# A change to a kernel

A Trainium2 kernel in Tile. Each change is traced through the code before it is run; then its result is given, and at the end why.

## The inputs

From the reference program:

~~~python
D_MODEL = 1024
BATCH = 1
SEQ = 256
DEPTH = 1
HEAD_DIM = 64
SWA_Q_HEADS = 8
SWA_KV_HEADS = 2
SWA_GROUP = SWA_Q_HEADS // SWA_KV_HEADS
WINDOW = 128
FOX_HEADS = 4
MLA_HEADS = 4
MLA_Q_RANK = 256
MLA_KV_RANK = 128
MLA_NOPE_DIM = 64
MLA_ROPE_DIM = 32
MLA_V_DIM = 64
ROPE_THETA = 10000.0
REL_BUCKETS = 32
REL_MAX_DIST = 128
D_FF = 2816
CONV_WIDTH = 3
Q_BLOCK = 128
EPS = 1e-6
NEG_INF = -1e30
SWA_WIDTH = SWA_Q_HEADS * HEAD_DIM
FOX_WIDTH = FOX_HEADS * HEAD_DIM
MLA_WIDTH = MLA_HEADS * MLA_V_DIM
MIX_WIDTH = SWA_WIDTH + FOX_WIDTH + MLA_WIDTH
SWA_COLS = (SWA_Q_HEADS + 2 * SWA_KV_HEADS) * HEAD_DIM
FOX_COLS = 3 * FOX_HEADS * HEAD_DIM + FOX_HEADS
MLA_COLS = MLA_Q_RANK + MLA_KV_RANK + MLA_ROPE_DIM
IN_COLS = SWA_COLS + FOX_COLS + MLA_COLS
MLA_QK_DIM = MLA_NOPE_DIM + MLA_ROPE_DIM
GLA_HEADS = 4
GLA_DK = 64
GLA_DV = 128
GLA_KEY_W = GLA_HEADS * GLA_DK
GLA_VAL_W = GLA_HEADS * GLA_DV
GLA_GATE_RANK = 16
GLA_GATE_NORMALIZER = 16.0
GLA_CHUNK = 64
def setup_inputs(seed=0):
    out = dict(first_inputs(seed))
    for name, value in second_inputs(seed + 1).items():
        if name != "x":
            out[name + "_2"] = value
    return out
def setup_inputs(seed=0):
    import zlib
    import numpy as np
    out = dict(_drawn_inputs(seed))
    spreads = {}
    factors = {'swa_sinks': 3.383,
     'b_alpha_2': 4.084,
     'gla_norm_g_2': 3.243,
     'pool_scale_2': 3.422,
     'b_router_group_2': 17.685,
     'b_router_expert_2': 27.131,
     'norm2_g_2': 2.881}
    for name, (base, spread) in spreads.items():
        noise = np.random.default_rng([zlib.crc32(name.encode()), seed]).standard_normal(out[name].shape)
        drawn = base * np.exp(spread * noise) if base else spread * noise
        out[name] = __import__('jax').numpy.asarray(drawn.astype(out[name].dtype))
    for name, factor in factors.items():
        out[name] = (out[name] * factor).astype(out[name].dtype)
    return out
~~~

## The kernel

This version passes the check below. Parts that the changes do not touch are left out, as marked.

~~~python
from contextlib import ExitStack, nullcontext
import numpy as np
import concourse.bass as bass
import concourse.tile as tile
from concourse import mybir
from concourse._compat import with_exitstack
F32 = mybir.dt.float32
F32R = mybir.dt.float32r
BF16 = mybir.dt.bfloat16
I32 = mybir.dt.int32
ACTF = mybir.ActivationFunctionType
ALU = mybir.AluOpType
# ... lines 13 to 18 left out
def constants():
# ... lines 20 to 34 left out
    oh = np.zeros((32, 384), f)
    ng = np.full((8, 384), NEG, f)
    for col in range(128, 256):
        oh[bucket[255 - col], col] = 1
        ng[:, col] = 0
    c["oh_rel"] = np.ascontiguousarray(np.roll(oh[:, ::-1], -1, 1))
# ... lines 41 to 58 left out
    for g, w in enumerate((2, 4, 8, 16)):
        for tt in range(256):
            lo = max(0, tt - w + 1)
            band[lo:tt + 1, g, tt] = f(1) / f(min(tt + 1, w))
            band[tt, g, tt] -= f(1)
# ... lines 64 to 78 left out
def emit(ctx, tc, I, C, out, dump=None, stop=None):
# ... lines 80 to 101 left out
    def queued():
        return tc.issue_after(line[0].ins) if line[0] else nullcontext()
# ... lines 104 to 119 left out
    def keep_warm(n, first=None):
        if n:
            b = bank()
            if first is not None:
                for _ in range(n):
                    mm(b[:, 0:128], first, first, True, True)
                return
            with tc.issue_after(last_mm[0].ins):
                for _ in range(n):
# ... lines 129 to 131 left out
    def tk(t):
        return slice(t * 128, (t + 1) * 128)
    plan, rings = [], []
    ready = {}
    free = [Slot(ring) for _ in range(NA)]
    def open_ring(st, n, **kw):
        i = len(rings)
        rings.append(i)
        p = st.enter_context(tc.tile_pool(name=f"ring{i}", bufs=n, **kw))
        free.extend(Slot(p) for _ in range(n))
        pump(n)
    def add_load(key, parts, second=(), keep=False):
        plan.append((key, parts, second, keep))
    def pump(n=1):
        rest = []
        for _ in range(n):
# ... lines 148 to 153 left out
            rest.append((key, second))
            while plan and plan[0][0] in ready:
                fill(*plan.pop(0)[:2])
        for r_ in rest:
            fill(*r_)
# ... lines 159 to 165 left out
    def drop(*keys):
        for k in keys:
            free.append(ready.pop(k)[1])
        pump(len(keys))
    turns, own, srcs = [0], [0], [spl, spl, spl, lent]
    def split(views, p=None):
        if p is None:
            p = srcs[turns[0] % len(srcs)]
            turns[0] += 1
        if p is lent:
# ... lines 176 to 179 left out
        else:
            i = own[0] % 3 if p is spl else ""
            own[0] += p is spl
            H, L = [p.tile([128, 1024], F32R, name="w" + q, tag=f"w{q}{i}") for q in "HL"]
        for f_, raw in views:
            hv, lv = f_(H), f_(L)
            act.activation(out=hv, in_=raw, func=ACTF.Copy)
            dve.tensor_tensor(out=lv, in0=raw, in1=hv.bitcast(F32), op=ALU.subtract)
# ... lines 188 to 190 left out
    def split_act(o, src, **kw):
        act.activation(out=o[0], in_=src, func=ACTF.Copy)
        last_low[0] = dve.tensor_tensor(out=o[1], in0=src, in1=o[0].bitcast(F32), op=ALU.subtract)
# ... lines 194 to 203 left out
    def feed(units, side=None, per=1, ahead=3):
        q = []
        n = 0
        for i in range(len(units)):
            while n < len(units) and n <= i + (ahead(i) if callable(ahead) else ahead):
                q.append(units[n][0]())
# ... lines 210 to 212 left out
    def step(side, n=1):
        if side is not None:
            for _ in range(n):
                if next(side, None) is None:
                    return
    def drain(side):
        for _ in side:
            pass
    def rr(*gens):
        gens = list(gens)
        while gens:
            for g_ in list(gens):
                if next(g_, None) is None:
# ... lines 226 to 231 left out
    def then(f):
        return lambda: None, lambda _: f()
# ... lines 234 to 244 left out
    def units_a(key, n, hT, evac, hold=False):
# ... lines 246 to 253 left out
        def mk(i, u):
# ... lines 255 to 259 left out
            def run(HL):
# ... lines 261 to 263 left out
                held.append((i, u, HL))
# ... lines 265 to 270 left out
    def units_rows(keys, aT, ys, tail, spare={}, mid=None, order=()):
        n = 2 * len(keys)
        held = []
        def one(c, t, HL, hfs, last):
            for hf in hfs:
                s_ = slice(hf * 512, (hf + 1) * 512)
                proj_a(ys[t][hf], (HL[0][:, s_], HL[1][:, s_]), aT(c, t), c == 0, last)
        def mk(c):
            def prep():
                HL = split([(lambda t: t[:, :], v3(take(keys[c // 2]), 2, 1024)[:, c % 2, :])],
                           spare.get(c))
# ... lines 282 to 284 left out
            def run(HL):
                one(c, 0, HL, (0, 1), c == n - 1)
                held.append((c, HL))
                if mid and c == n - 1:
                    mid()
                if c < n - tail or c == n - 1:
                    HLs = dict(held)
                    for o_ in c == n - 1 and order or [(c_, (0, 1), c_ == n - 1) for c_, _ in held]:
                        if callable(o_):
                            o_()
                        else:
                            one(o_[0], 1, HLs[o_[0]], o_[1], o_[2])
# ... lines 297 to 299 left out
    last_pow, last_sq, last_v = [None], [None], [None]
# ... lines 301 to 307 left out
    def diag_rows(o, r, n):
        dve.tensor_tensor(out=o, in0=ident[:, None, :].to_broadcast([128, n, 128]),
                          in1=r[:, 0:n, None].to_broadcast([128, n, 128]), op=ALU.mult)
    def rstd_halves(h0, h1, dve_half, by_sqrt=False):
        s = sm.tile([128, 2], F32, name="ssq", tag="ssq")
        j = yp.tile([128, 512], BF16, name="junk", tag="junk")
        act.activation(out=j, in_=h0, func=ACTF.Square, scale=1.0 / 32, accum_out=s[:, 0:1])
# ... lines 315 to 317 left out
        else:
            last_sq[0] = act.activation(out=j, in_=h1, func=ACTF.Square, scale=1.0 / 32, accum_out=s[:, 1:2])
# ... lines 320 to 323 left out
        if by_sqrt:
            act.activation(out=r[:, 1:2], in_=v[:, 0:1], func=ACTF.Sqrt)
            dve.reciprocal(r[:, 2:3], r[:, 1:2])
# ... lines 327 to 347 left out
    def first_norm(t):
        h0, h1 = x[:, t, 0:512], x[:, t, 512:1024]
        r = rstd_halves(h0, h1, t == 0, True)
        for q in range(2):
# ... lines 352 to 356 left out
            for i in range(4):
                k = 4 * q + i
                act.mul(hT[0][:, k, tk(t)], b[:, tk(i)], g_col[:, k:k + 1])
                dve.scalar_tensor_tensor(out=hT[1][:, k, tk(t)], in0=b[:, tk(i)], scalar=g_col[:, k:k + 1],
                                         in1=hT[0][:, k, tk(t)].bitcast(F32), op0=ALU.mult, op1=ALU.subtract)
    def post(y, t, g):
        r = rstd_halves(y[0], y[1], False)
        with tc.issue_after(last_v[0].ins):
# ... lines 365 to 367 left out
        for q in range(2):
            s_ = slice(q * 512, (q + 1) * 512)
            dve.scalar_tensor_tensor(out=x[:, t, s_], in0=y[q], scalar=r[:, 0:1], in1=x[:, t, s_],
# ... lines 371 to 376 left out
    def cload(name, shape, dt=F32, eng=None, p=const):
        t = p.tile(shape, dt, name="c_" + name)
# ... lines 379 to 432 left out
    def branch_loads(j):
        cs = slice(256 * j, 256 * j + 256)
# ... lines 435 to 439 left out
        branch_loads(j)
    wo2 = I["w_out_2"][0].rearrange("(k p) n -> p k n", p=128)
    for i in range(4):
        add_load(("wo2", i), [(lambda t: v3(t, 2, 1024), wo2[:, 2 * i:2 * i + 2, :])])
    pieces = [(slice(512 * h + a, 512 * h + b), h, slice(a, b))
              for h, a, b in ((0, 0, 512), (1, 0, 256), (1, 256, 512))]
    def gate_up_loads(b):
        whole = b != 2
        for nm in ("w_exp_gate_2", "w_exp_up_2"):
            for e in range(4 * b, 4 * b + 4):
                src = I[nm][0, e].rearrange("(p k) f -> p k f", k=8)
                halves = [[(lambda t, k=k: v3(t, 8, 256)[:, k, :], src[:, k, :])]
                          for k in (slice(0, 4), slice(4, 8))]
                if whole:
                    add_load((nm, e), [(lambda t: v3(t, 8, 256), src)], keep=True)
                else:
                    add_load((nm, e), *halves, keep=True)
    def down_loads(b):
        for s_ in [p_[0] for p_ in pieces] if b == 7 else [slice(0, 1024)]:
            for e in range(4 * b, 4 * b + 4):
                src = I["w_exp_down_2"][0, e].rearrange("(p c) n -> p c n", c=2)
                rows = [slice(0, 1), slice(1, 2)] if b == 1 else [slice(0, 2)]
                add_load(("ed", e), *[[(lambda t, c=c, s_=s_: v3(t, 2, 1024)[:, c, s_], src[:, c, s_])] for c in rows],
                         keep=True)
    def expert_loads():
        for b in range(8):
            gate_up_loads(b)
            if b:
                down_loads(b - 1)
        down_loads(7)
    expert_loads()
    pump(NA)
    hT = new_hT(hp)
    keep_warm(0, ones)
    for t in range(2):
        first_norm(t)
        keep_warm(0 if t else 4)
# ... lines 477 to 482 left out
    sx = ap_ctx.enter_context(tc.tile_pool(name="sx", bufs=2))
# ... lines 484 to 497 left out
    def bias_rows():
# ... lines 499 to 503 left out
        for i in range(2):
            d_ = dsc[:]
            dma(br[i], bass.AP(d_.tensor, d_.offset + 1536 * i, [[1, 128], [384, 4], [1, 256]]), pool)
            r_ = br[i][:]
            dve.tensor_copy(out=bias[:, 4 * i:4 * i + 4, :],
                            in_=bass.AP(r_.tensor, r_.offset + 255, [list(r_.ap[0]), [256, 4], [-1, 256]]))
# ... lines 510 to 527 left out
    def vec(name, i):
        c_ = vrow[name] + i
        return vecs[:, c_:c_ + 1]
    qT, kT = at("qT", [128, 4, 256]), at("kT", [128, 2, 256])
    vf, fz = at("vf", [128, 2, 384]), at("fz", [128, 2, 4])
    def k_evac(ps):
        for g in range(2):
            for r in range(2):
                (act.copy if r else dve.tensor_copy)(kT[64 * r:64 * r + 64, g, :], ps[64 * g:64 * g + 64, :])
    def cols_unit(key, i, c, evac):
        return unit_b((key, i), lambda r: v3(r, 8, 256)[:, :, tk(c)], 8, 128, hT, evac, c == 1)
    def vf_evac(t, ps):
        dve.tensor_tensor(out=fz[:, t, :], in0=ps[:, 384:388], in1=fbB, op=ALU.add)
        act.copy(vf[:, t, :], ps[:, 0:384])
    units = (units_a("vf", 388, hT, vf_evac, True)
             + [unit_b(("sk", 0), lambda r: v3(r, 8, 128), 8, 128, hT, k_evac, True)]
             + [cols_unit("sq", c // 2, c % 2, lambda ps, c=c: act.mul(qT[:, c, :], ps, 0.125)) for c in range(4)])
    feed(units[:6] + [then(bias_rows)] + units[6:])
    b = bank()
    pe.transpose(b[:, 0:vr], vt[0:vr, :], ident[0:vr, 0:vr])
    for i in range(2):
        pe.transpose(b[:, 32 + 88 * i:120 + 88 * i], cv[:, i, :], ident[0:88, 0:88])
    dve.tensor_copy(out=vecs[:, 0:vr], in_=b[:, 0:vr])
    dve.tensor_copy(out=convp.rearrange("p c k -> p (c k)"), in_=b[:, 32:32 + 176])
    with tc.issue_after(last_pow[0].ins):
        g_mix = gain_rows(I["group_norm"])
    dump("vf", vf)
# ... lines 555 to 560 stand in the diff
                           bias=nm[:, i:i + 1], accum_out=l[:, i:i + 1])
            if i % 2:
                yield 1
    def transpose_p(P, kt, eng):
        b = bank()
        for i in range(4):
            pe.transpose(b[:, tk(i)], P[:, i, tk(kt)], ident)
        pt = sx.tile([128, 512], F32, name="pt", tag="pt", bufs=5)
        (act.copy if eng else dve.tensor_copy)(pt, b)
        return pt
# ... lines 571 to 577 stand in the diff
        st = sx.tile([128, 1], F32, name="st1", tag="st1", bufs=4)
        j = yp.tile([128, 512], BF16, name="junk", tag="junk")
        act.activation(out=j[:, 0:w], in_=o[:, 0:w], func=ACTF.Square, accum_out=st, scale=float(w ** -0.5))
        yield 1
        rs = rstd(st, 1)
        g_ = g_mix[c0 // 4][:, 128 * (c0 % 4):128 * (c0 % 4) + w]
        dve.scalar_tensor_tensor(out=o[:, 0:w], in0=o[:, 0:w], scalar=rs[:, 0:1], in1=g_, op0=ALU.mult, op1=ALU.mult)
        b = bank()
        for i in range(nh // 2):
            pe.transpose(b[:, tk(i)], o[:, tk(i)], ident)
        split_act([h[:, c0:c0 + nh // 2, tk(n)] for h in mT], v3(b, nh // 2, 128))
        yield 1
    def swa(n):
        nk = 128 * (n + 1)
        per = 512 // nk
        m, l, nm, es = small("m8"), small("l8"), small("nm8"), small("es8")
        Ss = [s_tile(), s_tile()]
        for c0 in range(0, 4, per):
            bv = [v3(b, per, nk) for b in acc2()]
            for i in range(per):
                c = c0 + i
                for par in range(2):
                    r0 = 64 * par
                    mm(bv[par][:, i, :], qT[r0:r0 + 64, c, tk(n)], kT[r0:r0 + 64, c // 2, 0:nk], True, True)
# ... lines 602 to 608 stand in the diff
        dve.scalar_tensor_tensor(out=nm, in0=m, scalar=-1.0, in1=nsink, op0=ALU.mult, op1=ALU.min)
        dve.tensor_tensor(out=es, in0=nm, in1=nsink, op=ALU.subtract)
        act.activation(out=es, in_=es, func=ACTF.Exp)
        for g in range(2):
            yield from exps(Ss[g], nk, nm[:, 4 * g:4 * g + 4], l[:, 4 * g:4 * g + 4])
        dve.tensor_tensor(out=l, in0=l, in1=es, op=ALU.add)
        ob = bank()
        for g in range(2):
            pts = [transpose_p(Ss[g], kt, (g + kt) % 2) for kt in range(n + 1)]
            yield 1
            for i in range(4):
                h = 4 * g + i
                for kt in range(n + 1):
                    mm(ob[:, 64 * h:64 * h + 64], pts[kt][:, tk(i)], vf[:, kt, 64 * g:64 * g + 64], kt == 0, kt == n)
            yield 1
        yield from finish(n, ob, 0, 8, l)
    def causal(n, score, vsl, c0, mask):
        nk = 128 * (n + 1)
        m, l, nm = small("m8"), small("l8"), small("nm8")
        S = s_tile()
        bv = [v3(b, 2, nk) for b in acc2()]
        for i in range(2):
            score([b[:, i, :] for b in bv], i, n, nk)
# ... lines 632 to 638 stand in the diff
        dve.tensor_scalar(out=nm[:, 0:4], in0=m[:, 0:4], scalar1=-1.0, scalar2=None, op0=ALU.mult)
        yield from exps(S, nk, nm, l)
        pts = [transpose_p(S, kt, (n + kt) % 2) for kt in range(n + 1)]
        yield 1
        ob = bank()
        for h in range(4):
            for kt in range(n + 1):
                mm(ob[:, 64 * h:64 * h + 64], pts[kt][:, tk(h)], vsl(kt, h), kt == 0, kt == n)
        yield 1
        yield from finish(n, ob, c0, 4, l)
    cols = cload("cols", [128, 2], p=ab)
    tl = s_tile()
    tri, lf = tl[:, 0:2], tl[:, 2, 0:8].rearrange("p (t h) -> p t h", t=2)
    dma(tri, C["tri"], pool)
    fqT, fkT = at("fqT", [128, 2, 256]), at("fkT", [128, 2, 256])
    lfr, fm = at("lfr", [128, 2, 2, 4], F32R), at("fm", [128, 4, 384])
    def gates():
        az = sx.tile([128, 2, 4], F32, name="az", tag="az", bufs=1)
        act.activation(out=az, in_=fz, func=ACTF.Abs)
        act.activation(out=az, in_=az, func=ACTF.Exp, scale=-1.0)
        act.activation(out=az, in_=az, func=ACTF.Ln, bias=1.0)
        yield 1
        dve.scalar_tensor_tensor(out=lf, in0=fz, scalar=0.0, in1=az, op0=ALU.min, op1=ALU.subtract)
        trr = v3(sx.tile([128, 512], F32R, name="trr", tag="pt", bufs=5), 2, 256)
        act.activation(out=trr, in_=tri, func=ACTF.Copy)
        split_act([lfr[:, i] for i in range(2)], lf)
        for g in range(2):
            b = bank()
            for h in range(2):
                o = 256 * h
                for t in range(2):
                    for i in range(2):
                        mm(b[:, o + 128 * t:o + 256], lfr[:, i, t, 2 * g + h:2 * g + h + 1].to_broadcast([128, 128]),
                           trr[:, t, 128 * t:256], t == 0 and i == 0, t == 1 and i == 1, skip_group_check=True)
            bv, hs = v3(b, 2, 256), slice(2 * g, 2 * g + 2)
            dve.tensor_tensor(out=fm[:, hs, 128:384], in0=cmask[:, None, :].to_broadcast([128, 2, 256]), in1=bv,
                              op=ALU.subtract)
            dve.tensor_tensor(out=fm[:, hs, 0:128], in0=cmask[:, None, 128:256].to_broadcast([128, 2, 128]),
                              in1=bv[:, :, 0:128], op=ALU.subtract)
# ... lines 678 to 707 left out
    def latents(t, c_):
        st = sx.tile([128, 2], F32, name="st", tag="st")
        j = yp.tile([128, 512], BF16, name="junk", tag="junk")
        act.activation(out=j[:, 0:256], in_=c_[:, 0:256], func=ACTF.Square, accum_out=st[:, 0:1], scale=1.0 / 16)
        act.activation(out=j[:, 256:384], in_=c_[:, 256:384], func=ACTF.Square, accum_out=st[:, 1:2],
                       scale=float(128 ** -0.5))
        rs = rstd(st, 2)
        cn = yp.tile([128, 512], F32, name="xs", tag="xs", bufs=2)
        kr = sx.tile([128, 2, 32], F32, name="kr", tag="kr")
        dve.tensor_tensor(out=kr[:, 0, :], in0=c_[:, 384:416], in1=rk[:, t, 0:32], op=ALU.mult)
        dve.tensor_tensor(out=kr[:, 1, 0:16], in0=c_[:, 400:416], in1=rk[:, t, 32:48], op=ALU.mult)
        dve.tensor_tensor(out=kr[:, 1, 16:32], in0=c_[:, 384:400], in1=rk[:, t, 48:64], op=ALU.mult)
        dve.tensor_tensor(out=cn[:, 384:512].rearrange("p (h c) -> p h c", h=4),
                          in0=kr[:, 0, None, :].to_broadcast([128, 4, 32]),
                          in1=kr[:, 1, None, :].to_broadcast([128, 4, 32]), op=ALU.add)
        yield 1
        act.mul(cn[:, 0:256], c_[:, 0:256], rs[:, 0:1])
        dve.tensor_scalar(out=cn[:, 256:384], in0=c_[:, 256:384], scalar1=rs[:, 1:2], scalar2=None, op0=ALU.mult)
# ... lines 726 to 736 left out
    def expand():
# ... lines 738 to 759 left out
        act.copy(vm, v3(b, 2, 256))
# ... lines 761 to 778 left out
    feed([cols_unit("fq", 0, c, lambda ps, c=c: act.mul(fqT[:, c, :], ps, 0.125)) for c in range(2)]
         + [cols_unit("fk", 0, c, lambda ps, c=c: act.copy(fkT[:, c, :], ps)) for c in range(2)], side, 3)
# ... lines 781 to 794 left out
    def first(t):
        with tc.high_priority():
            steps = post(y2[t], t, g_post)
            next(steps)
            if t:
                with tc.issue_after(low[0].ins):
# ... lines 801 to 819 left out
    def later_loads():
        with tc.issue_after(last_pow[0].ins):
# ... lines 822 to 824 left out
    def conv(i, j, ps):
# ... lines 826 to 829 left out
        act.activation(out=u[:, i, :], in_=ps, func=ACTF.Identity,
# ... lines 831 to 835 left out
        if i == 0:
            act.activation(out=u[:, 0, :], in_=u[:, 0, :], func=ACTF.Gelu_apprx_tanh)
# ... lines 838 to 853 left out
    def gv_prep(c):
# ... lines 855 to 857 left out
        gv_hl.append(HL)
# ... lines 859 to 861 left out
    def first_up(jj, i, kh, t, HL):
# ... lines 863 to 868 left out
        if (i, kh) == (1, 1):
            ut = fx.tile([128, 512], F32, name="ut", tag="u", bufs=4)
            (act.copy if jj % 2 else dve.tensor_copy)(ut, first_u[t, jj])
            first_u[t, jj] = ut
    def first_unit(jj, i, kh):
# ... lines 874 to 881 left out
        def run(HL):
            first_up(jj, i, kh, 0, HL)
            pieces1.append((jj, i, kh, HL))
# ... lines 885 to 902 left out
    for j in range(2 * NS, 22):
        units += [up_unit(0, j), up_unit(1, j)]
        if j == 2 * NS:
            units.append(then(lambda: yd.extend([acc2(), acc2()])))
            units += downs[:j - 2]
        elif j > 2:
            units.append(downs[j - 3])
        if j in (14, 15, 18, 19):
            units.append(then(lambda c=(14, 15, 18, 19).index(j): gv_prep(c)))
# ... lines 912 to 916 left out
    free.append(Slot(lent))
# ... lines 918 to 932 left out
    with tc.issue_after(last_low[0].ins):
# ... lines 934 to 936 left out
    v2_ps.append(gv_run(1))
# ... lines 938 to 947 left out
    for t in range(2):
        (act.copy if t else dve.tensor_copy)(v2[:, t, :], v2_ps[t])
    with tc.issue_after(last_pow[0].ins):
# ... lines 951 to 991 left out
    def r_evac(h, ps):
        sg_ = bm1.tile([128, 2, 256], F32, name="mg", tag="mg", bufs=1)[:, 0]
        act.activation(out=sg_, in_=ps, func=ACTF.Sigmoid)
# ... lines 995 to 997 left out
    def gla():
# ... lines 999 to 1004 left out
        act.activation(out=lt, in_=zv, func=ACTF.Abs)
        act.activation(out=lt, in_=lt, func=ACTF.Exp, scale=-1.0)
        act.activation(out=lt, in_=lt, func=ACTF.Ln, bias=1.0)
        yield 1
        dve.scalar_tensor_tensor(out=la, in0=zv, scalar=0.0, in1=lt, op0=ALU.min, op1=ALU.subtract)
# ... lines 1010 to 1017 left out
        ke = bt("ke", [128, 2, 256])
        for c in range(2):
            for n in range(4):
                act.activation(out=ke[:, c, n * 64:(n + 1) * 64], in_=bv[:, c, n * 64:(n + 1) * 64],
                               func=ACTF.Exp, scale=-1.0, bias=bl[:, c, n:n + 1])
        yield 1
        eb = bt("eb", [128, 2, 256])
        act.activation(out=eb, in_=bv, func=ACTF.Exp)
        dve.tensor_tensor(out=ke, in0=ke, in1=kT2, op=ALU.mult)
        enb = bt("enb", [128, 2, 256], tag="t2b")
        act.activation(out=enb, in_=bv, func=ACTF.Exp, scale=-1.0)
        yield 1
        b = bank()
        for t in range(2):
            for c in range(2):
                o = (t * 2 + c) * 128
                pe.transpose(b[:, o:o + 128], ke[:, c, tk(t)], ident)
        kend = bt("kend", [128, 2, 256], tag="t2a")
        act.copy(kend, v3(b, 2, 256))
# ... lines 1037 to 1041 left out
        for n in range(3):
            t, r0 = n // 2, 64 * (n % 2)
            b = bank()
            for h in range(4):
                mm(b[64 * (h % 2):64 * (h % 2) + 64, tk(h // 2)],
                   kend[r0:r0 + 64, t, h * 64:(h + 1) * 64], v2[r0:r0 + 64, t, tk(h)],
                   True, True, skip_group_check=True)
# ... lines 1049 to 1056 left out
            st_.append(S)
# ... lines 1058 to 1060 left out
        for par in range(2):
# ... lines 1062 to 1069 left out
            dve.copy_predicated(out=sc, mask=gmask[:, None, :].to_broadcast([128, 4, 128]), data=v3(b, 4, 128))
            scs.append(sc)
            yield 1
        sq2 = bt("sq2", [128, 2, 2, 256], tag="t4")
        for par in range(2):
# ... lines 1075 to 1086 left out
            act.activation(out=sq2[:, par], in_=v3(ob, 2, 256), func=ACTF.Square)
# ... lines 1088 to 1099 left out
        for c in range(2):
            for h in (2 * c, 2 * c + 1):
                dve.tensor_tensor(out=rT[:, h, :], in0=oT2[:, h % 2, h // 2, :], in1=rT[:, h, :], op=ALU.mult)
            split_act([o_[:, 2 * c:2 * c + 2, :] for o_ in og], rT[:, 2 * c:2 * c + 2, :])
            yield 1
    pm = [bm1.tile([128, 4, 256], F32R, name="pm" + q) for q in "HL"]
    def pooling():
# ... lines 1107 to 1117 left out
        for q in range(2):
# ... lines 1119 to 1122 left out
            for i in range(2):
# ... lines 1124 to 1126 left out
                dve.scalar_tensor_tensor(out=pm[1][:, g, :], in0=ps, scalar=vec("pool_scale_2", g),
                                         in1=pm[0][:, g, :].bitcast(F32), op0=ALU.mult, op1=ALU.subtract)
# ... lines 1129 to 1133 left out
    def gate_unit(i, m):
        def evac(ps):
            act.activation(out=(mix[m] if i else mix_tile(m))[:, i], in_=ps, func=ACTF.Sigmoid)
# ... lines 1137 to 1156 left out
    def router_loads():
# ... lines 1158 to 1176 left out
        T("rk2", [128, 2, 32])
        T("Wt", [128, 2, 32])
        T("cnt_i", [1, 1], I32)
        for n, shape in (("lg", [128, 2, 36]), ("mx", [128, 2, 2]), ("e4", [128, 2, 4]), ("em", [128, 2, 32]),
                         ("ke", [128, 2, 32]), ("m8", [128, 2, 8]), ("k8", [128, 2, 8]), ("ex", [128, 2, 4]),
                         ("sc", [128, 2, 4]), ("cf", [1, 1])):
            G(n, shape)
        mo["A"] = G("A", [128, 32]).bitcast(BF16).rearrange("p (a b) -> p a b", a=2)
# ... lines 1185 to 1200 left out
        pool.tensor_tensor(out=wrt, in0=wrt, in1=gk[:, :, None].to_broadcast([128, 8, 36]), op=ALU.mult)
    work = []
    def steps(n):
        for _ in range(n):
            for g_ in list(work):
                if next(g_, None) is None:
                    work.remove(g_)
    def with_steps(us, n):
        return [(p_, lambda HL, r_=r_: (r_(HL), steps(n))) for p_, r_ in us]
    def finish_gla():
        for _ in rr(*work):
            pass
        b2_ctx.close()
        with tc.issue_after(last_pow[0].ins):
            router_loads()
        open_ring(ctx, 6, side="right", reuse_waits="tile")
        dump("og", og[0].bitcast(F32))
    r_units, p_units = [r_unit(h) for h in range(4)], units_a("pu", 512, hT, lambda t, b: (act.copy if t else dve.tensor_copy)(up[:, t, :], b))
    gates = [gate_unit(i, m) for m in range(8) for i in range(2)]
    units = with_steps([alpha_unit()], 0) + [then(lambda: work.append(gla()))]
    units += with_steps([qk_unit("gk", kT2, 1.0, 0), qk_unit("gk", kT2, 1.0, 1), qk_unit("gq", qT2, 0.125, 0),
                         qk_unit("gq", qT2, 0.125, 1)], 1)
    units += with_steps(r_units, 1) + with_steps(p_units, 1)
    units += [then(lambda: work.append(pooling()))] + with_steps(gates[:8], 1) + [then(finish_gla)] + gates[8:]
    units.append(then(lambda: (free.extend([Slot(hp2), Slot(hp2)]), pump(2))))
    units += [branch_unit(m) for m in range(8)]
    y2 = [acc2(), acc2()]
    xHL = []
    def switch():
# ... lines 1230 to 1249 stand in the diff
        b = bank()
# ... lines 1251 to 1257 stand in the diff
        for i in range(4):
            k = 4 * hf + i
            mm(lgb[t][:, 0:36], xTs[t, hf][:, tk(i)], mo["wrt"][:, k, :], k == 0, k == 7)
    def scale_logits(t):
        r = rstd_halves(x[:, t, 0:512], x[:, t, 512:1024], False)
        stt(R["lg"][:, t], lgb[t][:, 0:36], r[:, 0:1], mo["brt"], ALU.mult, ALU.add)
# ... lines 1264 to 1270 stand in the diff
        gm, gf = R["mx"][:, t, 0:1], R["mx"][:, t, 1:2]
        top(gm, G)
        stt(e4, G, gm, R["rev"][:, 4:8], ALU.is_ge, ALU.mult)
        top(gf, e4)
        dve.tensor_scalar(out=e4, in0=e4, scalar1=gf, scalar2=-3e38, op0=ALU.is_lt, op1=ALU.mult)
        tt(v3(em, 4, 8), e4[:, :, None].to_broadcast(bc), L, ALU.add)
        dve.max(out=m8, in_=em)
# ... lines 1278 to 1284 stand in the diff
                                  yp.tile([128, 1024], F32R, name="wL", tag="yg"))},
                     order=[(4, (0,), False), (4, (1,), False), (6, (0,), False), lambda: (turn(0, 0), turn(0, 1)), (5, (0,), False), (7, (0,), True), (6, (1,), False), lambda: (logits(0, 0), logits(0, 1), scale_logits(0), choose(0)), lambda: turn(1, 0), (5, (1,), False), (7, (1,), True), lambda: logits(1, 0)])
    feed(units + [then(switch)] + wu_)
    rs, rk2, Wt, cnt_i = mo["rs"], mo["rk2"], mo["Wt"], mo["cnt_i"]
    rev, iota, strib, onesb, g2, gf8 = (mo[n] for n in ("rev", "iota", "strib", "onesb", "g2", "gf8"))
    A = mo["A"]
    rb = []
    def rank(t):
        b = bank()
        if t:
            mm(b[:, 0:32], onesb, A[:, 0, :], True, False)
        mm(b[:, 0:32], strib, A[:, t, :], t == 0, True)
        stt(rk2[:, t], A[:, t], -1000.0, b[:, 0:32], ALU.mult, ALU.add)
        if t:
            for t_ in range(2):
                mm(b[0:1, 64:96], onesb[:, 0:1], A[:, t_, :], t_ == 0, t_ == 1)
            rb.append(b)
    def count(b):
        cf = R["cf"]
# ... lines 1304 to 1306 left out
        dve.tensor_copy(out=cnt_i, in_=cf)
    def weights():
        mx, ex, sc = R["mx"], R["ex"], R["sc"]
        tt(ex, R["lg"][:, :, 0:4], mx[:, :, 0:1].to_broadcast([128, 2, 4]), ALU.subtract)
        tt(sc[:, :, 0:1], R["m8"][:, :, 1:2], R["m8"][:, :, 0:1], ALU.subtract)
        act.activation(out=ex, in_=ex, func=ACTF.Exp)
        act.activation(out=sc[:, :, 0:1], in_=sc[:, :, 0:1], func=ACTF.Exp)
        table("silu_and_others")
        dve.tensor_reduce(out=sc[:, :, 1:2], in_=ex, axis=AX.X, op=ALU.add)
        stt(sc[:, :, 2:3], sc[:, :, 0:1], 1.0, sc[:, :, 1:2], ALU.add, ALU.mult)
        dve.reciprocal(sc[:, :, 2:3], sc[:, :, 2:3])
        tt(sc[:, :, 3:4], sc[:, :, 2:3], sc[:, :, 0:1], ALU.mult)
        for t in range(2):
            ke, k8 = R["ke"][:, t], R["k8"][:, t]
            for o, i in ((Wt[:, t], 0), (R["em"][:, t], 1)):
# ... lines 1322 to 1343 stand in the diff
                for i in range(2):
                    act.mul(xg[1][:, 2 * q + i, :], bv[:, i, 1], g2[:, 2 * q + i:2 * q + i + 1])
        if half:
            hots(0)
            for q in range(4):
# ... lines 1349 to 1356 stand in the diff
            for q in range(4):
                part(0, q)
                part(1, q)
        return xg, oh
    def back(et, b_, oh):
        sw = et.tile([128, 2, 4, 32], F32, name="sw", tag="a", bufs=1)
        oh = oh[:, :, 4 * (b_ % 2):4 * (b_ % 2) + 4, :]
        for t in range(2):
            wv = Wt[:, t, 4 * b_:4 * b_ + 4]
            tt(sw[:, t], oh[:, t].bitcast(F32), wv[:, :, None].to_broadcast([128, 4, 32]), ALU.mult)
        b = bank()
        for t in range(2):
            flip(b[:, tk(t)], sw[:, t].rearrange("p e r -> p (e r)"))
        for t in range(2):
            mm(b[:, 256:258], oh[:, t].rearrange("p e r -> p (e r)"), rs[:, t], t == 0, t == 1, skip_group_check=True)
        ohT = et.tile([128, 256], F32R, name="ohT", tag="ohT", bufs=2)
        wsl = et.tile([128, 2], F32, name="wsl", tag="wsl")
# ... lines 1374 to 1377 left out
    def final_start():
        slots = free.pop(0), free.pop(0)
        g, z = (s_.take() for s_ in slots)
        for q in range(2):
            b = bank()
            for k in range(4):
                c_ = 4 * q + k
                mm(b[:, tk(k)], ident[0:8, c_:c_ + 1].to_broadcast([8, 128]), gf8, True, True)
            act.copy(g[:, q * 512:(q + 1) * 512], b)
        return slots, g, v3(z, 2, 1024), sm.tile([128, 2, 4], F32, name="s4", tag="s4")
    def final_piece(st, ys, i):
        _, g, z, s4 = st
        s_, hf, o_ = pieces[i]
        for t in range(2):
            src = ys[t][hf][:, o_]
            if i == 2 and t == 1:
                zp = z[:, t, s_]
                dve.tensor_copy(out=zp, in_=src)
                dve.tensor_tensor_reduce(out=g[:, 1024:1024 + o_.stop - o_.start], in0=zp, in1=zp, op0=ALU.mult,
                                         op1=ALU.add, scale=1.0 / 1024, scalar=0.0, accum_out=s4[:, t, i:i + 1])
            else:
                act.activation(out=g[:, 1536:1536 + o_.stop - o_.start], in_=src,
                               func=ACTF.Square, scale=1.0 / 32, accum_out=s4[:, t, i:i + 1])
            if i < 2:
                tt(z[:, t, s_], src, g[:, s_], ALU.mult)
    def final(st):
        slots, g, z, s4 = st
        s2 = sm.tile([128, 2], F32, name="ssq", tag="ssq")
        dve.tensor_reduce(out=s2, in_=s4[:, :, 0:3], axis=AX.X, op=ALU.add)
        r = rstd(s2, 2)
        s_, hf, o_ = pieces[2]
        with tc.issue_after(last_v[0].ins):
            for t in range(2):
                tt(z[:, t, s_], z[:, t, s_] if t else ys[t][hf][:, o_], g[:, s_], ALU.mult)
        for q, t in ((0, 0), (0, 1), (1, 0), (1, 1)):
            zq = z[:, t, q * 512:(q + 1) * 512]
            if (q, t) == (0, 1):
                act.mul(zq, zq, r[:, t:t + 1])
            else:
# ... lines 1417 to 1424 stand in the diff
            identr = et.tile([128, 128], F32R, name="identr", bufs=1)
            dve.tensor_copy(out=identr, in_=ident)
        def gates(b_):
            xg, oh = nxt[0][b_ % 2], nxt[1]
            gu = bank()
            for i, nm in enumerate(("w_exp_gate_2", "w_exp_up_2")):
                raws = [v3(take((nm, 4 * b_ + c)), 8, 256) for c in range(4)]
                for k in range(8):
                    for c in range(4):
                        mm(gu[32 * c:32 * c + 32, i * 256:(i + 1) * 256], xg[:, k, 32 * c:32 * c + 32],
                           raws[c][:, k, :], k == 0, k == 7, skip_group_check=True)
                drop(*[(nm, 4 * b_ + c) for c in range(4)])
                if i == 0:
                    ohT, wsl, rsl = back(et, b_, oh)
# ... lines 1439 to 1451 stand in the diff
            for c in range(2):
                flip(b[:, tk(c)], a.rearrange("p (f c) -> p c f", c=2)[:, c, :])
            aT_ = et.tile([128, 2, 128], F32, name="aT_", tag="aT_", bufs=1)
            dve.tensor_copy(out=aT_, in_=v3(b, 2, 128))
            return aT_
        def down(b_, aT_, ohT, wsl):
            raws = [v3(take(("ed", 4 * b_ + c)), 2, 1024) for c in range(4)]
            yp_ = []
            def sums(i):
                s_, hf, o_ = pieces[i]
# ... lines 1462 to 1468 stand in the diff
                    final_piece(st, ys, i)
            for i, (s_, hf, o_) in enumerate(pieces):
                db = bank()[:, o_]
                for cc in range(2):
                    for c in range(4):
                        mm(db[32 * c:32 * c + 32, :], aT_[:, cc, 32 * c:32 * c + 32], raws[c][:, cc, s_],
                           cc == 0, cc == 1, skip_group_check=True)
                if i:
                    sums(i - 1)
                n = o_.stop - o_.start
                y = et.tile([128, 2, 256 if i == 1 else 512], F32R, name="y", tag=f"y{i % 2}", bufs=1)
                yp_.append(y)
                act.mul(y[:, 0, 0:n], db, wsl)
                stt(y[:, 1, 0:n], db, wsl, y[:, 0, 0:n].bitcast(F32), ALU.mult, ALU.subtract)
            sums(2)
            drop(*[("ed", 4 * b_ + c) for c in range(4)])
        held = None
        line[0] = last_mm[0]
        for b_ in range(8):
            a, ohT, wsl = gates(b_)
            if b_ % 2 and b_ < 7:
                nxt = gather(et, b_ // 2 + 1)
            if b_ == 7:
                st = final_start()
            if held:
                down(b_ - 1, *held)
            held = turned(a), ohT, wsl
        down(7, *held)
        line[0] = None
        return st
    turn(1, 1)
    keep_warm(3)
# ... lines 1501 to 1506 stand in the diff
    def second_half():
# ... lines 1508 to 1513 stand in the diff
            count(rb[0])
    last = [ctx.enter_context(tc.tile_pool(name=f"last{i}", bufs=1, reuse_waits="tile")) for i in range(5)]
    free.extend(Slot(p_) for p_ in last)
    free.append(Slot(xp))
# ... lines 1518 to 1524 stand in the diff
    with tc.For_i(1, nwin, 1):
        dve.tensor_scalar(out=rk2, in0=rk2, scalar1=-32.0, scalar2=None, op0=ALU.add)
        expert_loads()
        slot = free.pop(0)
        prev = v3(slot.take(), 4, 512)
        for i in range(4):
            dve.tensor_copy(out=prev[:, i], in_=ys[i // 2][i % 2])
        pump(len(free))
        st = experts(et, ys, prev=prev)
        final(st)
_INS = [
    "x", "attn_pre_norm", "w_in", "forget_bias", "swa_sinks", "rel_bias", "q_latent_norm", "w_uq",
    "kv_latent_norm", "w_ukv", "group_norm", "w_out", "attn_post_norm", "ffn_pre_norm", "w_up",
    "conv_w", "conv_b", "w_down", "ffn_post_norm", "norm1_g_2", "w_in_2", "w_alpha_up_2",
    "b_alpha_2", "gla_norm_g_2", "w_gla_branch_2", "pool_w_2", "pool_scale_2", "w_pool_branch_2",
# ... lines 1540 to 1542 left out
def kernel(**inputs):
# ... lines 1544 to 1551 left out
    ins = {n: dram(n, inputs[n]) for n in _INS}
    cst = {n: dram("const_" + n, a) for n, a in constants().items()}
    out = nc.dram_tensor("out_0_dram", (1, 256, 1024), F32, kind="ExternalOutput").ap()
    with tile.TileContext(nc) as tc:
        emit(tc, ins, cst, out)
    r = _run(nc, [arrays], core_ids=[0])
    return r.results[0]["out_0_dram"]
~~~

## The check

Each version is built for the chip and then run in the instruction-level simulator with its race detector on. The run must end, and the outputs must be finite and agree with the reference within bounds. A version can fail by a data race, a semaphore race, a deadlock, NaN or inf, wrong values, a read of memory that it has not written, or a refusal by the build. The simulator fills memory that was never written with NaN and refuses most reads of bytes that still belong to an earlier tile. Tile gives a tile its slot at its first write; tiles of one tag take their slots in the order in which the code first writes them, while other ready work may be reordered; a deadlock over slots is found when the kernel is built. The race detector takes semaphore waits and drains, with what follows from them, as order. Queue order serves between TensorE's matmuls and transposes, except in the row-tile case below; on another engine it does not order a compute instruction's write after an earlier compute instruction's read, whatever the distance. It also counts as data races, when nothing orders them, two engines on one PSUM bank and 32-partition quadrant, reads included; two matmuls from different row tiles of one tiling mode into one bank and quadrant; and two Pool instructions in which different Q7 cores both read or both write the same 16 partitions, the cores being counted from each operand's start partition. A wait on an engine's compute instruction covers its earlier compute instructions. Most reads of SBUF or PSUM bytes last written under another tensor's name are refused, padding included.

## Change 1, to the kernel above

~~~diff
--- before.py
+++ after.py
@@ -555,6 +555,7 @@
     cmask = cload("cmask", [128, 256], p=ab)
     def small(name):
         return sx.tile([128, 8], F32, name=name, tag=name, bufs=6)
+    last_red = [None]
     def exps(S, nk, nm, l):
         for i in range(4):
             act.activation(out=S[:, i, :nk], in_=S[:, i, :nk], func=ACTF.Exp,
@@ -571,7 +572,8 @@
     def finish(n, ob, c0, nh, l):
         w = 64 * nh
         r_ = small("r8")
-        dve.reciprocal(r_[:, 0:nh], l[:, 0:nh])
+        with tc.issue_after(last_red[0].ins):
+            dve.reciprocal(r_[:, 0:nh], l[:, 0:nh])
         o = sx.tile([128, 512], F32, name="o", tag="o")
         dve.tensor_tensor(out=v3(o, nh, 64), in0=v3(ob, nh, 64),
                           in1=r_[:, 0:nh, None].to_broadcast([128, nh, 64]), op=ALU.mult)
@@ -602,7 +604,7 @@
             for par in range(2):
                 for i in range(per):
                     h = 2 * (c0 + i) + par
-                    dve.tensor_tensor_reduce(
+                    last_red[0] = dve.tensor_tensor_reduce(
                         out=Ss[h // 4][:, h % 4, 0:nk], in0=bv[par][:, i, :], in1=bias[:, h, 256 - nk:256],
                         op0=ALU.add, op1=ALU.max, scale=1.0, scalar=-3e38, accum_out=m[:, h:h + 1])
                 yield 1
@@ -632,7 +634,7 @@
         for par in range(2):
             for i in range(2):
                 h = 2 * i + par
-                dve.tensor_tensor_reduce(
+                last_red[0] = dve.tensor_tensor_reduce(
                     out=S[:, h, 0:nk], in0=bv[par][:, i, :], in1=mask(h, n),
                     op0=ALU.add, op1=ALU.max, scale=1.0, scalar=-3e38, accum_out=m[:, h:h + 1])
             yield 1
@@ -1230,20 +1232,24 @@
         h_ctx.close()
         xh = ctx.enter_context(tc.tile_pool(name="xh", bufs=1, side="right", reuse_waits="tile"))
         xHL.extend(xh.tile([128, 2, 8, 128], F32R, name="x" + q) for q in "HL")
-    def split_x(t):
-        xH, xL = xHL
-        xv = x[:, t].rearrange("p (d k) -> p k d", k=8)
-        act.activation(out=xH[:, t], in_=xv, func=ACTF.Copy)
-        tt(xL[:, t], xv, xH[:, t].bitcast(F32), ALU.subtract)
+    def x_halves(t, hf):
+        ds = slice(64 * hf, 64 * hf + 64)
+        return [x[:, t, 512 * hf:512 * hf + 512].rearrange("p (d k) -> p k d", k=8)] + [x_[:, t, :, ds] for x_ in xHL]
+    def split_high(t, hf):
+        xv, xH, _ = x_halves(t, hf)
+        act.activation(out=xH, in_=xv, func=ACTF.Copy)
+    def split_low(t, hf):
+        xv, xH, xL = x_halves(t, hf)
+        tt(xL, xv, xH.bitcast(F32), ALU.subtract)
     R = mo
     def tt(o, a, c_, op):
-        dve.tensor_tensor(out=o, in0=a, in1=c_, op=op)
+        return dve.tensor_tensor(out=o, in0=a, in1=c_, op=op)
     def stt(o, a, sc, b, op0, op1):
         return dve.scalar_tensor_tensor(out=o, in0=a, scalar=sc, in1=b, op0=op0, op1=op1)
     def top(o, n):
         dve.tensor_reduce(out=o, in_=n, axis=AX.X, op=ALU.max)
     bc = [128, 4, 8]
-    lgb, xTs = {}, {}
+    lgb, xTs, last_xs = {}, {}, {}
     def turn(t, hf):
         s_ = slice(hf * 512, (hf + 1) * 512)
         tt(x[:, t, s_], x[:, t, s_], y2[t][hf], ALU.add)
@@ -1251,7 +1257,7 @@
         for i in range(4):
             last_mm[0] = pe.transpose(b[:, tk(i)], x[:, t, 512 * hf + 128 * i:512 * hf + 128 * i + 128], ident)
         xTs[t, hf] = yp.tile([128, 512], F32, name="xs", tag="xs", bufs=2)
-        (act.copy if hf else dve.tensor_copy)(xTs[t, hf], b)
+        last_xs[hf] = (act.copy if hf else dve.tensor_copy)(xTs[t, hf], b)
     def logits(t, hf):
         if hf == 0:
             lgb[t] = bank()
@@ -1264,7 +1270,14 @@
         rs_ = R["rs"][:, t]
         act.activation(out=rs_[:, 0:1], in_=r[:, 0:1], func=ACTF.Copy)
         tt(rs_[:, 1:2], r[:, 0:1], rs_[:, 0:1].bitcast(F32), ALU.subtract)
-        split_x(t)
+        if t == 0:
+            with tc.issue_after(last_xs[1].ins):
+                for hf in range(2):
+                    split_high(0, hf)
+            with tc.issue_after(last_xs[0].ins):
+                for hf in range(2):
+                    split_low(0, hf)
+    last_pick = [None]
     def choose(t):
         G, L = R["lg"][:, t, 0:4], R["lg"][:, t, 4:36].rearrange("p (g e) -> p g e", g=4)
         e4, em, ke, m8, k8 = (R[n][:, t] for n in ("e4", "em", "ke", "m8", "k8"))
@@ -1278,7 +1291,7 @@
         stt(v3(ke, 4, 8), v3(em, 4, 8), m8[:, 1:2], R["rev"][:, None, :].to_broadcast(bc), ALU.is_ge, ALU.mult)
         stt(ke, em, m8[:, 1:2], ke, ALU.is_gt, ALU.add)
         dve.max(out=k8, in_=ke)
-        dve.tensor_scalar(out=R["A"][:, t], in0=ke, scalar1=k8[:, 1:2], scalar2=None, op0=ALU.is_ge)
+        last_pick[0] = dve.tensor_scalar(out=R["A"][:, t], in0=ke, scalar1=k8[:, 1:2], scalar2=None, op0=ALU.is_ge)
     wu_ = units_rows([("wo2", i) for i in range(4)],
                      lambda c, t: (mix[c][:, 0, tk(t)], mix[c][:, 1, tk(t)]), y2, 4,
                      {5: lambda: (gb.tile([128, 1024], F32R, name="wH", tag="gain"),
@@ -1322,22 +1335,22 @@
                 dve.tensor_scalar(out=o, in0=ke, scalar1=k8[:, i:i + 1], scalar2=sc[:, t, 2 + i:3 + i],
                                   op0=ALU.is_equal, op1=ALU.mult)
             tt(Wt[:, t], Wt[:, t], R["em"][:, t], ALU.add)
-    def gather(et, p_, half=None):
+    def gather(et, p_, half=None, late=None):
         oh = et.tile([128, 2, 8, 32], F32R, name="oh", tag="oh", bufs=1)
         xg = [gb.tile([128, 8, 128], F32, name="xg", tag="gain") for _ in range(2)]
         bq = {}
         def hots(t):
-            tt(oh[:, t], rk2[:, t, 8 * p_:8 * p_ + 8, None].to_broadcast([128, 8, 32]),
+            last_pick[0] = tt(oh[:, t], rk2[:, t, 8 * p_:8 * p_ + 8, None].to_broadcast([128, 8, 32]),
                iota[:, None, :].to_broadcast([128, 8, 32]), ALU.is_equal)
-        def part(t, q):
+        def part(t, q, js=(0, 1)):
             if t == 0:
                 bq[q] = bank()
             for i in range(2):
-                for j in range(2):
+                for j in js:
                     mm(bq[q][:, i * 256:(i + 1) * 256], xHL[j][:, t, 2 * q + i, :],
                        oh[:, t].rearrange("p e r -> p (e r)"),
                        t == 0 and i == 0 and j == 0, t == 1 and j == 1, skip_group_check=True)
-            if t:
+            if t and 1 in js:
                 bv = bq[q].rearrange("p (k b s) -> p k b s", k=2, b=2)
                 ks = slice(2 * q, 2 * q + 2)
                 tt(xg[0][:, ks, :], bv[:, :, 0], g2[:, ks, None].to_broadcast([128, 2, 128]), ALU.mult)
@@ -1349,8 +1362,10 @@
                 part(0, q)
             half()
             hots(1)
-            for q in range(4):
-                part(1, q)
+            late()
+            for js in ((0,), (1,)):
+                for q in range(4):
+                    part(1, q, js)
         else:
             hots(0)
             hots(1)
@@ -1417,8 +1432,8 @@
                 dve.tensor_scalar(out=zq, in0=zq, scalar1=r[:, t:t + 1], scalar2=None, op0=ALU.mult)
             dma(out[0, tk(t), q * 512:(q + 1) * 512], zq, act if (q, t) == (0, 1) else sp)
         free.extend(slots)
-    def experts(et, ys, hook=None, prev=None, half=None):
-        nxt = gather(et, 0, half)
+    def experts(et, ys, hook=None, prev=None, half=None, late=None):
+        nxt = gather(et, 0, half, late)
         if hook:
             hook()
         if prev is None:
@@ -1439,13 +1454,13 @@
             a = et.tile([128, 256], F32, name="a", tag="a", bufs=1)
             act.activation(out=a, in_=gu[:, 0:256], func=ACTF.Silu, scale=rsl)
             stt(a, gu[:, 256:512], rsl, a, ALU.mult, ALU.mult)
-            if b_ == 0 and prev is None:
+            if b_ == 4 and prev is None:
                 for t in range(2):
                     for hf in range(2):
                         for xp_ in xHL:
                             mm(ys[t][hf].rearrange("p (d k) -> p d k", k=8), identr,
                                xp_[:, t].rearrange("p k d -> p d k")[:, 64 * hf:64 * hf + 64, :],
-                               xp_ is xHL[0], False, skip_group_check=True)
+                               False, False, skip_group_check=True)
             return a, ohT, wsl
         def turned(a):
             b = bank()
@@ -1462,7 +1477,7 @@
                 for t in range(2):
                     for j in range(2):
                         mm(ys[t][hf][:, o_], ohT[:, tk(t)], yp_[i][:, j, 0:o_.stop - o_.start],
-                           b_ == 0 and o_.start == 0 and prev is not None and j == 0, b_ == 7 and j == 1, skip_group_check=True)
+                           b_ == 0 and o_.start == 0 and j == 0, b_ == 7 and j == 1, skip_group_check=True)
                     if b_ == 7 and prev is not None:
                         tt(ys[t][hf][:, o_], ys[t][hf][:, o_], prev[:, 2 * t + hf, o_], ALU.add)
                 if b_ == 7:
@@ -1501,6 +1516,8 @@
     logits(1, 1)
     keep_warm(0)
     scale_logits(1)
+    with tc.issue_after(last_sq[0].ins):
+        split_high(1, 1)
     rank(0)
     dense.close()
     dump("x3", x)
@@ -1508,6 +1525,9 @@
         choose(1)
         rank(1)
         keep_warm(0)
+    def late():
+        with tc.issue_after(last_pick[0].ins):
+            split_low(1, 1)
     def after_gather():
         with tc.issue_after(last_v[0].ins):
             weights()
@@ -1518,7 +1538,7 @@
     pump(len(last) + 1)
     et = ctx.enter_context(tc.tile_pool(name="et", bufs=2, reuse_waits="tile"))
     ys = [acc2(), acc2()]
-    st = experts(et, ys, after_gather, half=second_half)
+    st = experts(et, ys, after_gather, half=second_half, late=late)
     dump("Wt", Wt)
     nwin = nc.values_load(cnt_i[0:1, 0:1], min_val=1, max_val=8)
     final(st)
~~~

### Trace

**Step 1. Inventory, hunk by hunk.**
- 555/571: `last_red = [None]` is added, and `finish` puts its `dve.reciprocal` under `issue_after(last_red[0].ins)`.
- 602/632: the DVE `tensor_tensor_reduce` results in `swa` and `causal` are stored in `last_red[0]`.
- 1230: `split_x(t)` is removed. `x_halves`, `split_high`, `split_low` are added, acting on xH/xL `[128, 2, 8, 128]` F32R. `tt` now returns its instruction.
- 1251: `last_xs[hf]` keeps the copy that ends `turn`.
- 1264: `scale_logits` calls the splits for `t == 0` only; `last_pick = [None]` is added.
- 1278: the last op of `choose` goes into `last_pick[0]`.
- 1322/1349: `gather` takes `late`; `part` takes `js`; `hots` sets `last_pick[0]`.
- 1417/1439/1462: `experts` takes `late`; the identity matmuls of x move from `b_ == 0` to `b_ == 4` with no start flag; `down` starts the ys banks itself.
- 1501/1508/1518: `split_high(1, 1)` after `scale_logits(1)`; `late()` calls `split_low(1, 1)`.

**Step 2. `last_red`.** Can `last_red[0]` be None in `finish`? `swa` runs its reduce loops before `yield from finish(...)`, and so does `causal`. The stored instruction is older in trace order than the reciprocal and both are DVE, so the edge points forward. When generators interleave, the held reduce may belong to another branch, yet it is still already traced. No cycle follows from the printed lines.

**Step 3. Shapes of the new split.** For `hf = 0`, `x[:, t, 0:512]` as `(d k)` with k=8 gives d of 64, so the view is `[128, 8, 64]`. `x_[:, t, :, 0:64]` is `[128, 8, 64]`. For `hf = 1` the slice is x 512:1024 and d 64:128. The list has three members, matching `xv, xH, xL`. Source and destination agree: element 8d+k goes to (k, d), as in the old `split_x`. ACT and DVE both write SBUF here, which is legal.

**Step 4. The t = 0 splits.** `scale_logits(0)` runs in the `order` lambda after `turn(0, 0), turn(0, 1)`. `last_xs[1]` is an `act.copy` and `last_xs[0]` a `dve.tensor_copy`, both from t = 0, because `turn(1, 0)` comes later. The loops call `split_high(0, 0)`, `split_high(0, 1)`, `split_low(0, 0)`, `split_low(0, 1)`. Coverage for t = 0 is d 0:64 and 64:128 in both xH and xL: complete.

**Step 5. The t = 1 splits: who writes each quarter?** The former `split_x(t)` wrote `xH[:, 1]` and `xL[:, 1]` in full from `scale_logits(1)`. The new body has `if t == 0:` with no other arm, so `scale_logits(1)` writes nothing to xHL. The calls for t = 1 are:
- `split_high(1, 1)`: writes `xH[:, 1, :, 64:128]`.
- `split_low(1, 1)` in `late`: writes `xL[:, 1, :, 64:128]`.

Is there a `split_high(1, 0)` or `split_low(1, 0)` anywhere? `turn` ends at the `last_xs[hf]` line and does not split. The `order` list, unchanged, has `turn(1, 0)` and `logits(1, 0)` and no split. `second_half` has `choose(1)`, `rank(1)`, `keep_warm(0)` and a count. The names are new in this diff, so an unchanged left-out line cannot call them. Hence `xH[:, 1, :, 0:64]` and `xL[:, 1, :, 0:64]` have no writer, 8 × 64 × 4 = 2048 bytes per partition in each tile.

**Step 6. Is the unwritten quarter read?** In `gather(et, 0, half, late)`, `part(1, q, (0,))` issues `mm(bq[q][:, i*256:(i+1)*256], xHL[0][:, 1, 2*q+i, :], oh[:, 1]...)`. The stationary operand is all 128 values of d. For q = 0, i = 0 this is `xH[:, 1, 0, 0:128]`, of which 0:64 was never written. The same holds for q = 3, i = 1 (k = 7), and for `js = (1,)` with xL. Could another writer have filled the tile under its own name? `xHL.extend(xh.tile(...) for q in "HL")` makes two fresh tiles from a pool opened after `h_ctx.close()` on the right side. Each is created once, and the only writers shown are the split helpers. The bytes are either untouched (NaN) or last written under another tensor's name. Either way the read is of memory that this tile never wrote. No schedule changes this.

**Step 7. `late` and ordering.** `late()` runs after `hots(1)`, so `last_pick[0]` is a traced DVE instruction and `split_low(1, 1)` is DVE. `last_sq[0]` is set by the `rstd_halves` call in `scale_logits(1)` on its ACT branch; a left-out line holds the other branch's code, but the third argument is `False` as before. No backward edge appears. `part` with `js=(0,)` then `(1,)` keeps four bq banks open; the start flag needs `t == 0 and i == 0 and j == 0`, so each bank is cleared once in the t = 0 pass, and evacuation needs `t and 1 in js`.

**Step 8. The ys flags.** In `down(0)`, piece 0 (half 0, 0:512) starts at j = 0 for each t. Piece 1 (half 1, 0:256) has `o_.start == 0`, so it starts as well and clears the whole bank's bits. Piece 2 (256:512) has start False; the Trainium skill's page "PSUM — Partial Sum Buffer" says a matmul without `first_mm` overwrites where the bit is clear, so its j = 0 write overwrites and j = 1 adds. `gates(4)` is emitted after `down(2)`, so the x matmuls add onto set bits in all columns. `down(7)` ends the group. With `prev` given, the x matmuls are skipped and the flags match the former ones. This part is sound, though the x matmuls at `b_ == 4` read the same missing quarter: `xp_[:, 1]` with d 0:64 for `hf = 0`.

**Step 9. Weighing.** The missing writes for (t = 1, hf = 0) are certain, and first met at the gather's `part(1, 0, (0,))`, before any expert output exists. NaN would follow only if the read were let through, and wrong values only if the old bytes were finite and accepted. For this matmul's read the check refuses bytes of an earlier tile and treats unwritten ones as a fault, so the read itself should be the first failure. No earlier race, deadlock or illegal operand was found. The forecast is a read of memory never written under this name.

Verdict before the run: it reads memory that it has not written, or goes out of bounds (chance of passing: 3 in 100).

### Result

The version read memory that it had not written, or went out of bounds.

~~~text
RuntimeError: Attempt to read data for sbuf tensor xH_5073 (id: 688) accessed memory that's potentially conflicting with
  - ogL_3674 (line 999, id: 524)
~~~

## Trying a fix

Step 5 already found this fault: no line writes d 0:64 of xH or xL at t = 1. The refused read is of xH_5073, likely the gather's part(1, q, (0,)), and the bytes still belong to ogL_3674 (line 999), as step 6 allowed.

~~~diff
--- before.py
+++ after.py
@@ -1518,5 +1518,6 @@
     scale_logits(1)
     with tc.issue_after(last_sq[0].ins):
-        split_high(1, 1)
+        for hf in range(2):
+            split_high(1, hf)
     rank(0)
     dense.close()
@@ -1528,5 +1529,6 @@
     def late():
         with tc.issue_after(last_pick[0].ins):
-            split_low(1, 1)
+            for hf in range(2):
+                split_low(1, hf)
     def after_gather():
         with tc.issue_after(last_v[0].ins):
~~~

Both halves of t = 1 are now written after turn(1, 0) and turn(1, 1) finish x, so all four quarters of xH and xL exist before part(1, q) and the matmuls at b_ == 4. Each added call stays behind the same same-engine edge as its neighbour and takes no tile. The remaining risk is a second fault in the moved ys accumulation or the new queue edges; by the flags in step 8 that is unlikely. Chance of passing: 90 in 100.

The patched version passed the check.

The run confirms that writing both halves of t = 1 removes the refused read and that no second fault stood behind it; it was not run on a chip. This is a cure. It holds the two calls for half 0 behind `last_sq[0]` and `last_pick[0]`, although that half of x is complete after `turn(1, 0)`. By the code, calls for half 0 placed between `turn(1, 0)` and `turn(1, 1)` would write the same bytes. The flags and edges of the change passed together, none alone.

## Why change 1 failed

The rule that decides the case is the check's: most reads of a tile where it has not itself written are refused, bytes still belonging to an earlier tile included. Before the change, `split_x(t)` filled all 128 values of d for each t, so the full-width reads in `part` were covered. A chip would be harmed too (not run): by the code, the gather and the later identity matmuls would use stale bytes in place of features 0:512 of tokens 128 to 255.

The trace in hindsight. Step 5 decided it by listing the writers for t = 1 and finding none for hf = 0; step 6 followed the full-width read in `part` and allowed for both kinds of unwritten bytes. Step 5 has one false detail: it puts a count in `second_half`, whereas `count(rb[0])` stands in `after_gather`, after `weights()`. The finding does not depend on it, since neither function splits x. Step 7 leans in part on left-out lines for the other branch of `rstd_halves`. The failing run stopped on the read and did not settle the flags of steps 7 and 8. The patched version keeps their edges and flags and passed, which bears out their conclusions for the whole, though not for each edge alone.

To carry over. When one full-tile write is broken into per-half calls at scattered places, list every (tile, half) pair for each buffer and find its call before the first full-width read.
